# A change to a kernel

A Trainium2 kernel in Tile. Each change is traced through the code before it is run; then its result is given, and at the end why.

## The inputs

From the reference program:

~~~python
D_MODEL = 2048
BATCH = 1
SEQ = 256
DEPTH = 1
HEAD_DIM = 128
ATTN_GROUPS = ((128, 1), (512, 4), (2048, 16))
N_GROUPS = 3
ATTN_HEADS_PER_GROUP = 8
ATTN_QKV_WIDTH = N_GROUPS * ATTN_HEADS_PER_GROUP * HEAD_DIM
ATTN_OUT_WIDTH = ATTN_HEADS_PER_GROUP * HEAD_DIM
HGRN_HEADS = 8
HGRN_KEY_DIM = 128
HGRN_VAL_DIM = 128
HGRN_WIDTH = HGRN_HEADS * HGRN_KEY_DIM
HGRN_CHUNK = 64
ROPE_THETA = 10000.0
NORM_EPS = 1e-6
D_FF = -(-8 * D_MODEL // (3 * 256)) * 256
IN_COLS = 3 * ATTN_QKV_WIDTH + 4 * HGRN_WIDTH + 2 * D_MODEL
kernel_name = "hybrid_dilated_attn_hgrn2_gated_block"
_drawn_inputs = setup_inputs
def setup_inputs(seed: int = 0) -> dict:
    key = jax.random.key(seed)
    ks = jax.random.split(key, 16)
    f32 = jnp.float32
    def w(k, shape, fan_in):
        return jax.random.normal(k, shape, f32) * (fan_in ** -0.5)
    def gain(k, shape):
        return 1.0 + 0.02 * jax.random.normal(k, shape, f32)
    return {
        "x": jax.random.normal(ks[0], (BATCH, SEQ, D_MODEL), f32),
        "w_in": w(ks[1], (DEPTH, D_MODEL, IN_COLS), D_MODEL),
        "w_attn_branch": w(ks[2], (DEPTH, ATTN_OUT_WIDTH, D_MODEL), ATTN_OUT_WIDTH),
        "w_hgrn_branch": w(ks[3], (DEPTH, HGRN_HEADS * HGRN_VAL_DIM, D_MODEL), HGRN_HEADS * HGRN_VAL_DIM),
        "w_mix_out": w(ks[4], (DEPTH, D_MODEL, D_MODEL), D_MODEL),
        "hgrn_lower_bounds": 0.1 * jax.random.normal(ks[5], (DEPTH + 1, HGRN_WIDTH), f32),
        "hgrn_norm_gain": gain(ks[6], (DEPTH, HGRN_HEADS * HGRN_VAL_DIM)),
        "norm_mix_pre": gain(ks[7], (DEPTH, D_MODEL)),
        "norm_mix_post": gain(ks[8], (DEPTH, D_MODEL)),
        "w_ffn_gate_up": w(ks[9], (DEPTH, D_MODEL, 2 * D_FF), D_MODEL),
        "w_ffn_down": w(ks[10], (DEPTH, D_FF, D_MODEL), D_FF),
        "norm_ffn_pre": gain(ks[11], (DEPTH, D_MODEL)),
        "norm_ffn_post": gain(ks[12], (DEPTH, D_MODEL)),
    }
def setup_inputs(seed=0):
    import zlib
    import numpy as np
    out = dict(_drawn_inputs(seed))
    spreads = {}
    factors = {'hgrn_lower_bounds': 5.505,
     'hgrn_norm_gain': 3.56,
     'norm_mix_post': 3.467,
     'norm_ffn_pre': 3.494,
     'norm_ffn_post': 5.042}
    for name, (base, spread) in spreads.items():
        noise = np.random.default_rng([zlib.crc32(name.encode()), seed]).standard_normal(out[name].shape)
        drawn = base * np.exp(spread * noise) if base else spread * noise
        out[name] = __import__('jax').numpy.asarray(drawn.astype(out[name].dtype))
    for name, factor in factors.items():
        out[name] = (out[name] * factor).astype(out[name].dtype)
    return out
~~~

## The kernel

This version passes the check below. Parts that the changes do not touch are left out, as marked.

~~~python
from collections import deque
from contextlib import ExitStack
from itertools import product
import numpy as np
import concourse.bacc as bacc
import concourse.bass as bass
import concourse.tile as tile
from concourse import mybir
from concourse._compat import with_exitstack
from concourse.bass_utils import run_bass_kernel_spmd
from concourse.masks import make_identity
F32 = mybir.dt.float32
# ... lines 13 to 17 left out
P = 128
S = 256
D = 2048
KD = D // P
FF = 5632
KF = FF // P
# ... lines 24 to 28 left out
COL_Q, COL_K, COL_V = 0, 3072, 6144
COL_QR, COL_FR, COL_IR, COL_GR = 9216, 10240, 11264, 12288
COL_GA, COL_GB = 13312, 15360
H7 = (0, 1, 2)
PLAIN = [(m, 0) for m in range(KD // 2)]
GATE_UP = [(3, 0), (4, 0), (0, 1), (5, 0), (1, 1), (6, 0), (2, 1), (7, 0)]
FOUR = [(4, 0), (0, 1), (5, 0), (1, 1), (6, 0), (2, 1), (3, 1), (7, 0)]
MIX = [
    [(2, 0), (3, 0), (4, 0), (0, 1), (5, 0), (6, 0), (1, 1), (7, 0)],
    [(2, 0), (3, 0), (0, 1), (4, 0), (1, 1), (5, 0), (6, 0), (7, 0)],
]
GATE_UP3 = [(3, 0), (4, 0), (0, 2), (5, 0), (1, 1), (6, 0), (2, 2), (7, 0)]
# ... lines 41 to 48 stand in the diff
        self.xs, self.evac = xs, evac
        self.pre, self.mid, self.post = pre, mid, post
        self.per = 4 if kind == "W" else 2
        self.width = 1024 // self.per
        self.steps = nk // self.per
        self.banks = None
class Wide:
    def __init__(self, w, cols, order, xs, seven, evac, flip, prep=None, pre=None, mid=None,
                 turn=None, halves=False):
        self.w, self.cols, self.order, self.xs, self.seven = w, cols, order, xs, seven
        self.evac, self.flip, self.prep, self.pre, self.mid = evac, flip, prep, pre, mid
        self.turn, self.halves, self.post = turn, halves, None
        self.last7 = max((i for i, (m, s) in enumerate(order) if s), default=None)
        self.bank, self.open, self.rest = {}, set(), None
class Joined:
    def __init__(self, first, second):
        self.parts, self.n = (first, second), first.shape[-1]
    def __getitem__(self, at):
        rows, c = at
# ... lines 68 to 71 left out
def tile_hybrid_block(ctx: ExitStack, tc: tile.TileContext, t, out):
    nc = tc.nc
    PSUM = bass.MemoryType.PSUM
    cpool = ctx.enter_context(tc.tile_pool(name="cpool", bufs=1, reuse_waits="tile"))
    stream = ctx.enter_context(tc.tile_pool(name="stream", bufs=1, reuse_waits="tile"))
    rpool = ctx.enter_context(tc.tile_pool(name="rpool", bufs=1, reuse_waits="tile"))
    hpool = ctx.enter_context(tc.tile_pool(name="hpool", bufs=1, reuse_waits="tile"))
    accp = ctx.enter_context(tc.tile_pool(name="accp", bufs=4, space=PSUM))
    auxp = ctx.enter_context(tc.tile_pool(name="auxp", bufs=4, space=PSUM))
    ctx.enter_context(tc.manual_schedule())
    serial = [0]
    def nm(s):
        serial[0] += 1
        return f"{s}_{serial[0]}"
    def rslot(s):
        return rpool.tile([P, 1024], F32R, tag="r", bufs=16, name=nm(s))
    def hslot(s):
        return hpool.tile([P, 2, 512], F32, tag="h", bufs=4, name=nm(s))
    def aux():
        return auxp.tile([P, 512], F32, tag="aux", name=nm("aux"))
    def acc_bank():
        return accp.tile([P, 512], F32, tag="acc", name=nm("acc"))
    def p3(s, dtype, n, bufs, tag=None):
        return wide_pool[-1].tile([P, n], dtype, tag=tag or s, bufs=bufs, name=nm(s))
# ... lines 96 to 99 left out
    def rsqrt_mean(dst, ss, n, bias=None):
# ... lines 101 to 103 left out
        nc.scalar.activation(y, ss, AF.Ln, scale=1.0 / n, bias=bias[0])
        nc.scalar.activation(y, y, AF.Exp, scale=-0.5)
# ... lines 106 to 111 left out
        nc.vector.scalar_tensor_tensor(
            out=dst, in0=a, scalar=1.5, in1=y, op0=OP.add, op1=OP.mult
# ... lines 114 to 132 left out
    r1c = cpool.tile([P, 2], F32, name="r1c")
# ... lines 134 to 138 left out
    dram = ctx.enter_context(
        tc.tile_pool(name="dram", bufs=1, space=bass.MemoryType.DRAM, reuse_waits="tile")
    )
    ph1 = ExitStack()
    kp = ph1.enter_context(tc.tile_pool(name="kp", bufs=1, reuse_waits="tile"))
    amask = kp.tile([P, 2, 512], F32, name="amask")
# ... lines 145 to 148 left out
    ph0 = ExitStack()
    wide_pool = [ph0.enter_context(tc.tile_pool(name="p0", bufs=1, reuse_waits="tile"))]
    cs = wide_pool[0].tile([P, 2, S], F32, name="cs")
    gainr = []
    fp = []
# ... lines 154 to 160 stand in the diff
        ph0.close()
        wide_pool.pop()
        fp.append(ph1.enter_context(tc.tile_pool(name="fp", bufs=1, reuse_waits="tile")))
        attnT.append(Split("attnT", 8))
        recT.append(Split("recT", 8))
    blocks, chunks, wides, steps = [], [], [], []
    items_pre = {}
    items, slots, loaded = [], [], [0]
    def add(*args, **kw):
        b = Block(*args, **kw)
        blocks.append(b)
        for c in range(b.steps):
            j = len(chunks)
            if c % 2 == 0:
# ... lines 175 to 191 stand in the diff
        wides.append(b)
        for i in range(len(b.order)):
            n = len(steps)
            slots.append(lambda n=n: load_wide(n))
            items.append((steps, n, len(slots) - 1))
            steps.append([b, i, None, None])
# ... lines 198 to 201 left out
    def raw_slot():
        return stream.tile([P, 2048], F32, tag="raw", bufs=N_RAW, name=nm("raw"))
    def load_pair(j):
        raw = raw_slot()
        for i in range(2):
            b, c = chunks[j + i][:2]
            dst = chunks[j + i][2] = raw[:, i * 1024 : (i + 1) * 1024]
            rows = b.per * P
            src = b.w[c * rows : (c + 1) * rows, b.col : b.col + b.width]
            nc.sync.dma_start(
                dst.rearrange("p (k c) -> p k c", k=b.per),
                src.rearrange("(k p) c -> p k c", p=P),
            )
    def load_wide(n, pieces=None):
        b, i = steps[n][:2]
        m, by7 = b.order[i]
        if steps[n][2] is None:
            steps[n][2] = raw_slot()
        raw = steps[n][2]
        if by7 == 2:
            pieces = ((0, (1,)), (1, (0, 1)))
            nc.sync.dma_start(raw[:, :512], pre[n][:, :512])
        for g, ks in pieces or ((0, (0, 1)), (1, (0, 1))):
            at = g * 1024 + ks[0] * 512
            src = b.w[
                (2 * m + ks[0]) * P : (2 * m + ks[-1] + 1) * P, b.cols[g] : b.cols[g] + 512
            ]
            nc.sync.dma_start(
                raw[:, at : at + 512 * len(ks)].rearrange("p (k c) -> p k c", k=len(ks)),
                src.rearrange("(k p) c -> p k c", p=P),
            )
    pre, pre_in = {}, {}
    def weight_sums(jobs):
        def pieces(n):
            b, i = steps[n][:2]
            m = b.order[i][0]
            return [
                b.w[(2 * m + k) * P : (2 * m + k + 1) * P, b.cols[g] : b.cols[g] + 512]
                for g, k in product(range(2), repeat=2)
            ]
        def copy(n, lo):
            if lo == 0:
                pre[n] = dram.tile([P, 2048], F32, name=nm("presum"))
            r = pieces(n)
            for at, q in ((1, 0), (2, 0), (0, 1), (3, 3))[lo : lo + 2]:
                nc.gpsimd.dma_start(pre[n][:, at * 512 : (at + 1) * 512], r[q])
        def add(n, to, src):
            nc.gpsimd.dma_start(pre[n][:, to * 512 : (to + 1) * 512], src, accum_op=OP.add)
        stages = (
            (lambda n: copy(n, 0), lambda n: copy(n, 2)),
            (lambda n: add(n, 1, pieces(n)[1]), lambda n: add(n, 2, pieces(n)[2])),
            (lambda n: add(n, 0, pre[n][:, 1024:1536]),),
            (lambda n: add(n, 3, pre[n][:, :512]),),
        )
        for at in range(len(jobs) + 3):
            for lag in (3, 2, 1, 0):
                for part in stages[lag]:
                    if 0 <= at - lag < len(jobs):
                        part(jobs[at - lag])
# ... lines 261 to 284 stand in the diff
            n = items[i][1]
            if n in pre:
                pre_in[n] = sum_slot()
# ... lines 288 to 294 stand in the diff
            nc.gpsimd.tensor_copy(beats, ahead[:, 1023:1024])
            for q in work:
                advance(q)
    def split(i):
        if i < len(items):
            kind, n = items[i][:2]
            (split_wide if kind is steps else split_chunk)(n)
    def prepare(i):
        split(i + AHEAD)
        fetch_sums(i + AHEAD + 2)
        if i + AHEAD < len(items):
            load_upto(items[i + AHEAD][2] + N_RAW)
    def multiply(i):
        kind, n = items[i][:2]
        if kind is chunks:
            multiply_chunk(n)
            return
        b, c = steps[n][:2]
# ... lines 313 to 320 left out
    def wslot():
        return stream.tile([P, 2048], F32R, tag="w", bufs=N_SPLIT, name=nm("w"))
    def split_chunk(j):
        raw, w = chunks[j][2], wslot()
        chunks[j][3:] = wh, wl = w[:, :1024], w[:, 1024:]
        nc.scalar.activation(wh, raw, AF.Copy)
        nc.vector.tensor_sub(wl, raw, wh.bitcast(F32))
    def split_first(n, at):
        b, i, raw = steps[n][:3]
        if steps[n][3] is None:
            steps[n][3] = wslot(), p3("wl", F32R, 2048, 3)
        hi, lo = steps[n][3]
        c = slice(at * 512, (at + 1) * 512)
        nc.scalar.activation(hi[:, c], raw[:, c], AF.Copy)
        nc.vector.tensor_sub(lo[:, c], raw[:, c], hi[:, c].bitcast(F32))
    def multiply_chunk(j, sides=(0, 1)):
        b, c = chunks[j][:2]
        wh, wl = (w.rearrange("p (k c) -> p k c", k=b.per) for w in chunks[j][3:])
        if b.banks is None:
            b.banks = [acc_bank() for _ in range(2)]
        for s in sides:
            if s == 1 and c == 0 and b.mid:
                b.mid()
            for kk in range(b.per):
                k = b.per * c + kk
                first, last = k == 0, k == b.nk - 1
                xh, xl, both = b.xs(k)
# ... lines 348 to 355 left out
                pair = [(b.banks[s], h, both), (b.banks[s][:, :S], l, xh)]
                for i, (ps, x, y) in enumerate(pair if k % 2 == 0 else pair[::-1]):
                    mm(ps, x, y, first and i == 0, last and i == 1)
    def split_wide(n):
# ... lines 360 to 363 left out
        if (b, i) == spare:
            hi, lo = (Joined(below("spare"), below("spare")[:, :512]) for _ in range(2))
# ... lines 366 to 370 left out
        hi, lo = wslot(), p3("wl", F32R, 2048, 3)
# ... lines 372 to 398 left out
        steps[n][3] = hi, lo, high, low
# ... lines 400 to 410 left out
        def prod(key, x, w, j, last=False):
# ... lines 412 to 488 left out
    def pair_sums(src, out, slot, pairs=H7):
# ... lines 490 to 502 left out
    class Split:
        def __init__(self, s, nk, slot=rslot):
# ... lines 505 to 507 left out
        def __call__(self, k):
            x = self.slots[k // 2]
            both = self.flat[k // 2][:, k % 2 * 512 : k % 2 * 512 + 512]
# ... lines 511 to 528 left out
        def turned(self, src, n0, n):
            for i in range(n):
                ps = aux()
                for kk in range(2):
                    for b in range(2):
                        at = kk * S + b * P
                        c = (2 * i + kk) * P
                        nc.tensor.transpose(ps[:, at : at + P], src[:, b, c : c + P], ident)
# ... lines 537 to 539 left out
    def transpose_in(src, gcol, dst, c, apart=False):
        ps = []
        for k in (2 * c, 2 * c + 1):
# ... lines 543 to 545 left out
            for b in range(2):
                nc.tensor.transpose(
                    ps[-1][:, b * P : (b + 1) * P],
                    src[k // 4][:, b, (k % 4) * P : (k % 4 + 1) * P],
                    ident,
                )
        def high(kk):
            k = 2 * c + kk
            nc.scalar.activation(dst(k)[0], ps[kk], AF.Copy, scale=gcol[:, k : k + 1])
# ... lines 555 to 563 left out
    def row_broadcast(dst, rc):
        ds = [small("diag", P, 2) for _ in range(2)]
# ... lines 566 to 570 left out
        ps = aux()
        for b in range(2):
            mm(ps[:, b * P : (b + 1) * P], ones[:, :P], ds[b], True, True)
        yield
        nc.scalar.activation(dst, ps[:, :S], AF.Copy)
# ... lines 576 to 582 stand in the diff
            try:
                next(q[0])
            except StopIteration:
                q.popleft()
                return
    def flush(q):
        while q:
            advance(q)
    tick, beat = [0], [0]
    def advance_lanes():
        tick[0] += 1
        for lane in lanes:
            if lane is lanes[1] and not lane and queue:
                lane.append(attention())
            advance(lane)
    def flush_lanes():
        while queue or any(lanes):
            advance_lanes()
    xt = [hslot("x") for _ in range(4)]
    xv = t["x"][0].rearrange("(b p) c -> p b c", p=P)
    xT = Split("xT", KD)
    def load_x(j, lo=0, hi=512):
        nc.sync.dma_start(xt[j][:, :, lo:hi], xv[:, :, j * 512 + lo : j * 512 + hi])
    def sumsq(dst, pieces):
        for j, x in enumerate(pieces):
# ... lines 608 to 613 left out
    def add_parts(dst, ss):
        nc.vector.tensor_reduce(
            dst, ss.rearrange("p (b j) -> p b j", b=2), op=OP.add, axis=mybir.AxisListType.X
        )
    def opening():
        ss, s2 = small("ss"), small("s2")
        yield from sumsq(ss, xt)
        gainr.append(rslot("gainr").bitcast(F32))
# ... lines 622 to 624 left out
        rsqrt_mean(r1c, s2[:, :2], D)
        ready.add("r1c")
# ... lines 627 to 630 left out
        for _ in range(24):
# ... lines 632 to 638 left out
        for _ in range(2):
# ... lines 640 to 658 left out
    def keep_warm(n):
        ps = aux()
        for _ in range(n):
            mm(ps, warm[:, :P], warm, True, True)
    def start():
        keep_warm(WARM)
# ... lines 665 to 667 left out
        high, low = transpose_in(xt, colg, xT, 0, True)
# ... lines 669 to 672 left out
        keep_warm(BRIDGE)
# ... lines 674 to 677 left out
    def more_x(c):
        if 0 < c < KD // 2 - 1:
            transpose_in(xt, colg, xT, c + 1)
        if c == 2:
            lanes[1].append(pair_sums(xT, x7, lambda: rslot("so"), range(4)))
    fT, staysT, movesT, gN, iN = {}, {}, {}, {}, {}
    def turned_inputs():
        planes = {}
        for half, name in product(range(2), "fq"):
            planes[name, half] = rslot("planes").bitcast(U16)
            for z in range(2):
                c = slice(z * 512, (z + 1) * 512)
                nc.sync.dma_start_transpose(
                    planes[name, half][:, z * 1024 : (z + 1) * 1024].rearrange("p (n t) -> p n t", n=4),
                    waits[name, half][:, c],
# ... lines 693 to 699 left out
        def join(copy, half, z, to, c, plane):
            copy(
                to.bitcast(U16).rearrange("p (h t z) -> p z h t", h=4, z=2)[:, z],
                plane[:, z * 1024 : (z + 1) * 1024]
                .rearrange("p (h c t) -> p c h t", h=4, c=2)[:, c],
# ... lines 705 to 710 stand in the diff
                for c in range(2):
                    join(nc.scalar.copy, half, z, f[:, c * 512 : (c + 1) * 512], c, planes["f", half])
                for c, to in enumerate((stays, moves)):
                    join(nc.vector.tensor_copy, half, z, to[:, 512:], c, planes["q", half])
                yield
            by_head = f.rearrange("p (c h t) -> p h c t", c=2, h=4)
            for h in range(4):
                g = 4 * half + h
                nc.vector.tensor_scalar(
                    by_head[:, h], by_head[:, h], lb1[:, g : g + 1], lb[:, g : g + 1],
                    op0=OP.mult, op1=OP.add,
                )
# ... lines 723 to 729 stand in the diff
        keys = ((0, 0), (0, 1), (1, 0), (1, 1))
        if b.rest:
            for key in keys:
                complete(b, key)
            yield
        for key in keys:
            then(key, b.rest[key] if b.rest else b.bank[key])
# ... lines 737 to 739 left out
    def stored(names, func):
        def ev(b):
            def then(key, src):
                s, g = key
                e = b.rest[key]
                nc.scalar.activation(e, src, func, scale=r1c[:, s : s + 1])
                if names[g] not in waits:
                    waits[names[g]] = dram.tile([S, 512], F32, name=nm("waits"))
                nc.scalar.dma_start(waits[names[g]][s * P : (s + 1) * P, :], e)
            return totals(b, then)
        return ev
    def planes_stored(names, func, then_table=None):
        def ev(b):
            while "r1c" not in ready:
                yield
            for key in ((0, 0), (0, 1), (1, 0), (1, 1)):
                complete(b, key)
            for s, g in product(range(2), repeat=2):
                yield
                e, flat = b.rest[s, g], (ptile("flat") if s else amask[:, g, :]).bitcast(U16)
                nc.scalar.activation(e, e, func, scale=r1c[:, s : s + 1])
                nc.scalar.activation(
                    flat.rearrange("p (z c) -> p z c", z=2),
                    e.bitcast(U16).rearrange("p (c z) -> p z c", z=2), AF.Copy,
                )
                if names[g] not in waits:
                    waits[names[g]] = dram.tile([S, 1024], U16, name=nm("waits"))
                nc.scalar.dma_start(waits[names[g]][s * P : (s + 1) * P, :], flat)
            yield
            if then_table:
                nc.scalar.preload_act_table_set(then_table)
        return ev
    def evac_i(b):
        def then(key, src):
            s, g = key
            if s == 0:
                iN[g] = hslot("v")
            nc.scalar.activation(iN[g][:, s, :], src, AF.Copy, scale=r1c[:, s : s + 1])
        return totals(b, then)
    def evac_g(b):
        def then(key, src):
            s, g = key
            if s == 0:
                gN[g] = hslot("g")
            d = gN[g][:, s, :]
            nc.scalar.activation(d, src, AF.Silu, scale=r1c[:, s : s + 1])
            nc.vector.tensor_mul(d, d, gainr[0][:, g * 512 : (g + 1) * 512])
        return totals(b, then)
    def nslot(s):
        return fslot(s).rearrange("p (b c) -> p b c", b=2)
    def fetch(dst, key, rows, **sizes):
        nc.sync.dma_start(dst, waits[key].rearrange(rows, **sizes))
    def fetch_values(half):
        for g in range(3):
            vN[half, g] = nslot("v")
            fetch(vN[half, g], ("v", g, half), "(j two) c -> j two c", two=2)
    def fetch_gate(key, slot):
        def go():
            gates[key] = slot("gate")
# ... lines 799 to 810 stand in the diff
                nc.scalar.activation(w[o : o + 64], src[n : n + 64], AF.Copy)
            yield
            u = src
            nc.vector.tensor_mul(u, src, by_rows(cos, 2))
            nc.vector.tensor_mul(w, w, by_rows(sin, 2))
# ... lines 816 to 838 stand in the diff
                        mm(ps[:, P * (g + 1) : P * (g + 2)], q[:, h, own], k[:, h, own], True, True)
            yield
            ps, ms = [], []
            for par in range(2):
                p, m = ptile("p"), small("m")
                nc.vector.tensor_tensor_reduce(
                    out=p, in0=scores[par], in1=amask[:, par, :], scale=1.0, scalar=3e38,
                    op0=OP.add, op1=OP.min, accum_out=m[:, 0:1],
                )
                nc.scalar.activation(p, p, AF.Exp, scale=-1.0, bias=m[:, 0:1], accum_out=m[:, 1:2])
# ... lines 849 to 856 left out
            banks = [aux(), aux()]
            for c, (par, p) in product(range(4), enumerate(ps)):
                at = c % 2 * S + par * P
                nc.tensor.transpose(
                    banks[c // 2][:, at : at + P], p[:, c * P : (c + 1) * P], ident
                )
            yield
            for p, bank in zip(ps, banks):
                nc.scalar.activation(p, bank, AF.Copy)
            yield
            o = aux()
            for c in range(2):
                mm(o[:, :S], vN[half, 0][:, c, hs], ps[0][:, c * S : (c + 1) * S], c == 0, False)
            for c, par in product(range(2, 4), range(2)):
# ... lines 871 to 881 stand in the diff
        ov = o[:, :S].rearrange("p (two j) -> p two j", two=2)
        def high():
            nc.scalar.activation(hi.rearrange("p (j two) -> p two j", two=2), ov, AF.Copy)
        def low():
            nc.vector.tensor_sub(
                lo.rearrange("p (j two) -> p two j", two=2), ov,
                attnT[0].f32(k).rearrange("p (j two) -> p two j", two=2),
            )
        return [high, low]
    def recurrence(half):
        f, stays, moves, g = fT[half], staysT[half], movesT[half], gN[half]
        keys = moves[:, :512], stays[:, :512]
        queries = stays[:, 512:], moves[:, 512:]
        def strided(x, at, *dims):
            x = x[:, :]
            return bass.AP(
                tensor=x.tensor, offset=x.offset + at, ap=[list(x.ap[0])] + [list(d) for d in dims]
# ... lines 899 to 903 left out
        at, ends = (fslot(n) for n in ("at", "end"))
        hl = fp[0].tile([P, 1024], F32R, tag="f", bufs=N_F, name=nm("hl"))
        hl = [(hl[:, :512], hl[:, 512:])]
        nc.gpsimd.memset(at, 0.0)
        hold[0] = True
        if half == 0:
            nc.vector.tensor_copy(onesr, ones)
        for c in range(2):
            nc.vector.tensor_scalar(keys[c], chunk(f, c), -1.0, 1.0, op0=OP.mult, op1=OP.add)
        used, end = 0, f
        def high(c, n):
            nc.scalar.activation(hl[c][0], ends[:, n * 512 : (n + 1) * 512], AF.Copy)
        def low(c, n):
            nc.vector.tensor_sub(
                hl[c][1], ends[:, n * 512 : (n + 1) * 512], hl[c][0].bitcast(F32)
            )
        def added(c):
            ps = aux()
            for n in range(2):
                mm(ps, onesr, hl[c][n], n == 0, n == 1)
            return ps
        def on_diagonal(c, ps):
            nc.vector.copy_predicated(
                at[:, c * 512 : (c + 1) * 512].rearrange("p (e t) -> p e t", e=4),
                ident[:, None, :].to_broadcast([P, 4, P]).bitcast(I32),
                ps.rearrange("p (e t) -> p e t", e=4),
            )
        yield
        for c in range(2):
# ... lines 933 to 939 stand in the diff
        for c in range(2):
            nc.vector.tensor_mul(queries[c], queries[c], chunk(f, c))
        low(1, 1)
        yield
# ... lines 944 to 955 left out
        hold[0] = False
        yield
        yield
        for lev, w in enumerate((*LEVELS, 64)):
# ... lines 960 to 974 left out
            for x, l, r, c in ((keys[1], slice(0, w), 1, 1), (queries[0], slice(w, 2 * w), 0, 0)):
# ... lines 976 to 1009 left out
        for h in range(4):
            hs = slice(h * P, (h + 1) * P)
            mm(ps[:, hs], keys[0][:, hs], queries[1][:, hs], True, True)
        for h in range(4):
            hs = slice(h * P, (h + 1) * P)
            nc.tensor.transpose(turned_at[:, hs], at[:, hs], ident)
# ... lines 1016 to 1020 left out
        v = iN[half]
        o = [aux(), aux()]
        for h in range(4):
            hs = slice(h * P, (h + 1) * P)
            mm(o[0][:, hs], a0[:, hs], v[:, 0, hs], True, True)
            mm(o[1][:, hs], a2[:, hs], v[:, 0, hs], True, False)
            mm(o[1][:, hs], at[:, 512 + h * P : 512 + (h + 1) * P], v[:, 1, hs], False, True)
        yield
        ss, rr = small("ss"), small("rr")
        for i in range(2):
            junk = ptile("junk")
            for h in range(4):
                hs = slice(h * P, (h + 1) * P)
                nc.scalar.activation(
                    junk[:, hs], o[i][:, hs], AF.Square,
# ... lines 1036 to 1040 left out
        rt = fslot("rt").rearrange("p (b c) -> p b c", b=2)
        for i in range(2):
            for h in range(4):
                hs = slice(h * P, (h + 1) * P)
                nc.vector.scalar_tensor_tensor(
                    out=rt[:, i, hs], in0=o[i][:, hs], scalar=rr[:, 4 * i + h : 4 * i + h + 1],
                    in1=g[:, i, hs], op0=OP.mult, op1=OP.mult,
# ... lines 1048 to 1050 left out
        for j in range(2):
            ps = aux()
            for h in range(2):
                for i in range(2):
                    hs = slice((2 * j + h) * P, (2 * j + h + 1) * P)
                    nc.tensor.transpose(
                        ps[:, h * S + i * P : h * S + (i + 1) * P], rt[:, i, hs], ident
                    )
            recT[0].put(2 * half + j, ps.rearrange("p (h t) -> p h t", h=2))
# ... lines 1060 to 1074 stand in the diff
        def go(banks):
            part[j] = rslot("part").bitcast(F32).rearrange("p (b c) -> p b c", b=2)
            for i in range(2):
                nc.vector.tensor_mul(part[j][:, i, :], banks[i], gates["r", j][:, i, :])
                yield
        return go
    def evac_attn_branch(j):
        def go(banks):
            if not yT:
                yT.append(Split("yT", KD))
            y = gates["a", j]
            for i in range(2):
                nc.vector.tensor_mul(y[:, i, :], banks[i], y[:, i, :])
                nc.vector.tensor_add(y[:, i, :], y[:, i, :], part[j][:, i, :])
                yield
            turns.append(yT[0].turned(y, 2 * j, 2))
        return go
    zg, hx, gpost, zss = {}, {}, [], []
    h_t, hT = {}, []
    def begin_mix():
        flush(evacs)
        nc.scalar.preload_act_table_set("natural_log_exp_and_others")
        zss.append(small("zss"))
        for j in range(2):
            gpost.append(rslot("gpost").bitcast(F32))
# ... lines 1100 to 1103 left out
        for j in range(4):
            hx[j] = rslot("hx").bitcast(F32).rearrange("p (b c) -> p b c", b=2)
# ... lines 1106 to 1111 left out
    def mix_gain(j, i, b):
        if j not in zg:
            zg[j] = hslot("zg")
# ... lines 1115 to 1127 left out
    def residual(j, lo=0, hi=512, sides=(0, 1), spread=True):
# ... lines 1129 to 1140 left out
    def turn_side(m, s):
# ... lines 1142 to 1148 left out
        for kk in range(2):
            k = 2 * m + kk
            nc.scalar.activation(
                hT[0](k)[0][:, t], ps[:, kk * P : (kk + 1) * P], AF.Copy,
                scale=colg[:, 16 + k : 17 + k],
# ... lines 1154 to 1243 left out
    def end_phase1():
        ph1.close()
        p3 = ctx.enter_context(tc.tile_pool(name="p3", bufs=1, reuse_waits="tile"))
        wide_pool.append(p3)
    act_t, h7 = [], {}
    def turn_act(u):
        flat, turned = u
# ... lines 1251 to 1267 left out
        act_t.append(dram.tile([P, 1024], F32, name=nm("acts")))
# ... lines 1269 to 1289 left out
        for key in ((0, 0), (0, 1), (1, 0), (1, 1)):
# ... lines 1291 to 1330 left out
    def down_gain(j, i, b):
        if i == 0:
            fz[j] = rslot("fz").bitcast(F32).rearrange("p (b c) -> p b c", b=2)
# ... lines 1334 to 1347 left out
    def so_far_of(ss, i):
        b = small("base")
        nc.vector.tensor_reduce(
            b[:, 0:1], ss[:, 4 * i : 4 * i + 3], op=OP.add, axis=mybir.AxisListType.X
        )
        nc.vector.tensor_scalar(b[:, 0:1], b[:, 0:1], 1.0 / D, EPS, op0=OP.mult, op1=OP.add)
# ... lines 1354 to 1356 left out
    def finish(i, j):
# ... lines 1358 to 1365 left out
        def store(j, lo=0, hi=512, eng=nc.sync):
            z = fz[j][:, i, lo:hi]
            nc.vector.scalar_tensor_tensor(
                out=z, in0=z, scalar=r3, in1=h_t[j][:, i, lo:hi], op0=OP.mult, op1=OP.add
            )
            eng.dma_start(out[0, i * P : (i + 1) * P, j * 512 + lo : j * 512 + hi], z)
        if i == 1:
            ps, z = aux(), fz[0][:, i, :]
            mm(ps, ident, h_t[0][:, i, :], True, False)
        rsqrt_mean(r3, sq, D, bases[i])
        if i == 1:
# ... lines 1377 to 1388 stand in the diff
        store(1)
# ... lines 1390 to 1398 stand in the diff
            advance_lanes()
    def begin_wides():
        flush(lanes[0])
        flush(evacs)
        while 1 not in h7:
            advance(lanes[1])
    def more_y(c):
        if c == 3:
            lanes[1].append(y_sums())
    def y_sums():
# ... lines 1409 to 1417 stand in the diff
    early = [
        ("g", "g", COL_GR, 512),
        (("q", 0), ("q", 1), COL_QR, 512),
        (("f", 0), ("f", 1), COL_FR, 512),
# ... lines 1422 to 1427 stand in the diff
    for n, (k0, k1, col, step) in enumerate(early):
        ev = {
            "i": evac_i, "g": evac_g,
# ... lines 1431 to 1458 stand in the diff
                       lambda k: yT[0].after(turns)(k), lambda m: y7[m], evac_mix, j == 0,
                       pre=begin_mix if j == 0 else None)
        if j == 0:
            wides[-1].post = lambda c: flush(turns) if c == 1 else None
    together = len(items) - 2
    w = t["w_ffn_gate_up"][0]
    spare = None
# ... lines 1466 to 1472 stand in the diff
        add_wide_block(t["w_ffn_down"][0], (1024 * j, 1024 * j + 512), DOWN[j], act,
                       lambda m: a7[m], evac_down, j % 2 == 1, prep=prep_act,
                       pre=begin_down if j == 0 else None, turn=3 if j == 0 else None)
# ... lines 1476 to 1484 stand in the diff
    load_wide(0, ((1, (0,)), (1, (1,))))
    loaded[0] = 1
    for j in range(1, 4):
        if j < 3:
# ... lines 1489 to 1491 left out
    load_upto(AHEAD + N_RAW - 1)
    for i in range(len(items)):
        kind, n, _ = items[i]
        b, c = kind[n][:2]
        wide = kind is steps
        if wide:
            now[0] = b
        if c == 0 and b.pre:
            b.pre()
        if not wide and n in items_pre:
            items_pre[n]()
        if together <= i < together + 5:
            if i == together:
                flush(evacs)
# ... lines 1506 to 1513 left out
        if b.post:
            b.post(c)
        advance(evacs)
        if wide and c == b.turn:
            flush(evacs)
            turned.append(turn_act(turns.popleft()))
        advance(turned)
        for _ in range(2):
            if turns and type(turns[0]) is not tuple:
# ... lines 1523 to 1526 left out
        if c == (len(b.order) if wide else b.steps) - 1:
            evacs.append(b.evac(b if wide else b.banks))
# ... lines 1529 to 1547 left out
def _tables():
# ... lines 1549 to 1554 left out
    amask = np.full((P, 2, 512), 1e30, np.float32)
# ... lines 1556 to 1568 left out
def kernel(**inputs):
# ... lines 1570 to 1576 left out
    for name, a in arrays.items():
        args[name] = nc.dram_tensor(
# ... lines 1579 to 1585 left out
~~~

## The check

Each version is built for the chip and then run in the instruction-level simulator with its race detector on. The run must end, and the outputs must be finite and agree with the reference within bounds. A version can fail by a data race, a semaphore race, a deadlock, NaN or inf, wrong values, a read of memory that it has not written, or a refusal by the build. The simulator fills memory that was never written with NaN and refuses most reads of bytes that still belong to an earlier tile. Tile gives a tile its slot at its first write; tiles of one tag take their slots in the order in which the code first writes them, while other ready work may be reordered; a deadlock over slots is found when the kernel is built. The race detector takes semaphore waits and drains, with what follows from them, as order. Queue order serves between TensorE's matmuls and transposes, except in the row-tile case below; on another engine it does not order a compute instruction's write after an earlier compute instruction's read, whatever the distance. It also counts as data races, when nothing orders them, two engines on one PSUM bank and 32-partition quadrant, reads included; two matmuls from different row tiles of one tiling mode into one bank and quadrant; and two Pool instructions in which different Q7 cores both read or both write the same 16 partitions, the cores being counted from each operand's start partition. A wait on an engine's compute instruction covers its earlier compute instructions. Most reads of SBUF or PSUM bytes last written under another tensor's name are refused, padding included.

## Change 1, to the kernel above

~~~diff
--- before.py
+++ after.py
@@ -41,8 +41,9 @@
 GATE_UP4 = [(4, 0), (5, 0), (0, 2), (6, 0), (1, 1), (2, 2), (3, 1), (7, 0)]
 GATE_UP5 = [(5, 0), (6, 0), (0, 2), (2, 2), (1, 1), (4, 2), (3, 1), (7, 0)]
 DOWN = [[(m, m in by7) for m in range(KF // 2)] for by7 in (range(4, 20, 3), (2, 4, 7, 10, 13, 16, 18))]
-PAUSE, QUIET, BESIDE = (96, 138), 9, (166, 181)
-N_F, N_RAW, N_SPLIT, AHEAD, WARM, BRIDGE = 17, 3, 3, 2, 8, 2
+ADDING, QUIET, FETCH, BESIDE = 36, 10, 12, (112, 116, 159, 163)
+SETS = (10, 5, 5, 4, 4)
+N_F, N_RAW, N_SPLIT, AHEAD, WARM, BRIDGE = 16, 3, 3, 2, 8, 2
 class Block:
     def __init__(self, kind, w, nk, col, xs, evac, pre=None, mid=None, post=None):
         self.kind, self.w, self.nk, self.col = kind, w, nk, col
@@ -154,7 +155,7 @@
     def fslot(s):
         return fp[0].tile([P, 1024], F32, tag="f", bufs=N_F, name=nm(s))
     def ptile(s):
-        pool, n = (wide_pool[-1], 2) if wide_pool else (fp[0], 5)
+        pool, n = (wide_pool[-1], 2) if wide_pool else (fp[0], 7)
         return pool.tile([P, 512], F32, tag="p", bufs=n, name=nm(s))
     def end_phase0():
         flush(evacs)
@@ -175,17 +176,14 @@
                 slots.append(lambda j=j: load_pair(j))
             items.append((chunks, j, len(slots) - 1))
             chunks.append([b, c, None, None, None])
-    def add_wide(w, nk, col, xs, ev, post=None):
-        for i in range(2):
-            add("W", w, nk, col + 256 * i, xs, both_halves(ev, i), post=post if i == 0 else None)
-    def both_halves(ev, i):
+    def both_halves(ev):
         def go(banks):
             s = ptile("sum").rearrange("p (h t) -> p h t", h=2)
             for n, ps in enumerate(banks):
                 nc.scalar.activation(s[:, n, :], ps[:, S:], AF.Copy)
             for n, ps in enumerate(banks):
                 nc.vector.tensor_add(s[:, n, :], ps[:, :S], s[:, n, :])
-            yield from ev(i, s)
+            yield from ev(s)
         return go
     def add_wide_block(*args, **kw):
         b = Wide(*args, **kw)
@@ -261,24 +259,25 @@
                     yield
             yield
             yield
-    def weight_sums_beside(jobs):
+    def weight_sums_beside(jobs, slot):
         for n in jobs:
-            x = [fslot("pre") for _ in range(2)]
+            x = [slot("pre") for _ in range(2)]
             b, i = steps[n][:2]
             m = b.order[i][0]
             r = [x[g][:, c * 512 : (c + 1) * 512] for g, c in ((0, 1), (0, 0), (1, 0), (1, 1))]
             for q, (g, k) in enumerate(product(range(2), repeat=2)):
                 rows = slice((2 * m + k) * P, (2 * m + k + 1) * P)
                 nc.gpsimd.dma_start(r[q], b.w[rows, b.cols[g] : b.cols[g] + 512])
-                if q % 2:
+            for _ in range(4):
+                yield
+            for at, (to, by) in enumerate(((2, 0), (0, 1), (1, 2), (3, 1))):
+                nc.vector.tensor_add(r[to], r[to], r[by])
+                if at % 2:
                     yield
-            yield
-            for to, by in ((2, 0), (0, 1), (1, 2), (3, 1)):
-                nc.gpsimd.tensor_add(r[to], r[to], r[by])
-                yield
             pre[n] = dram.tile([P, 2048], F32, name=nm("presum"))
             for g in range(2):
                 nc.gpsimd.dma_start(pre[n][:, g * 1024 : (g + 1) * 1024], x[g])
+            for _ in range(3):
                 yield
     def fetch_sums(i):
         if i < len(items) and items[i][0] is steps:
@@ -288,7 +287,7 @@
                 nc.sync.dma_start(pre_in[n], pre[n][:, 512:])
     def ahead_of_time(i):
         kind, n = items[i][:2]
-        busy = n // 8 < QUIET if kind is steps else not PAUSE[0] <= n < PAUSE[1]
+        busy = n // 8 < QUIET if kind is steps else n < ADDING
         work = [q for q, at in zip(beside, BESIDE) if i >= at] + [back] * busy
         if any(work):
             ahead = items[i + 3][0][items[i + 3][1]][2]
@@ -576,7 +575,7 @@
     def by_rows(row, n):
         return row[:, None, :].to_broadcast([P, n, S])
     evacs, turns, lanes, queue = deque(), deque(), [deque(), deque()], deque()
-    back, beside, turned, hold, gathers = deque(), (deque(), deque()), deque(), [False], []
+    back, beside, turned, hold, gathers = deque(), [deque() for _ in BESIDE], deque(), [False], []
     ready = set()
     def advance(q):
         if q:
@@ -705,6 +704,7 @@
             )
         while not fp:
             yield
+        nc.sync.dma_start(amask, t["amask"])
         for half in range(2):
             f, stays, moves = fT[half], staysT[half], movesT[half] = [fslot(n) for n in ("f", "st", "mv")]
             for z in range(2):
@@ -723,7 +723,6 @@
             lanes[0].append(recurrence(half))
             for _ in range(11):
                 yield
-        nc.sync.dma_start(amask, t["amask"])
     def totals(b, then):
         while "r1c" not in ready:
             yield
@@ -799,12 +798,13 @@
             fetch(gates[key], key, "(b p) c -> p b c", p=P)
         return go
     qkT, vN = {}, {}
-    def evac_rope(key, tab, then=None):
+    def evac_rope(kind, pair, g, tab, then=None):
         cos = tabs[:, tab, :]
         sin = tabs[:, tab + 1, :]
-        def ev(i, src):
-            if i == 0:
-                qkT[key] = fslot("qk").rearrange("p (h t) -> p h t", h=4)
+        def ev(src):
+            if kind == "q":
+                both = fslot("qk").rearrange("p (z h t) -> p z h t", z=2, h=2)
+                qkT["q", pair, g], qkT["k", pair, g] = both[:, 0], both[:, 1]
             yield
             w = ptile("w").rearrange("p (h t) -> p h t", h=2)
             for o, n in ((0, 64), (64, 0)):
@@ -816,23 +816,24 @@
             if not then:
                 yield
             nc.vector.tensor_add(
-                qkT[key][:, 2 * i : 2 * i + 2, :].rearrange("p h (two j) -> p h two j", two=2),
+                qkT[kind, pair, g].rearrange("p h (two j) -> p h two j", two=2),
                 u.rearrange("p h (j two) -> p h two j", two=2),
                 w.rearrange("p h (j two) -> p h two j", two=2),
             )
-            if i == 1 and then:
+            if then:
                 then()
         return ev
-    attnT, recT, heads = [], [], ([], [])
+    attnT, recT = [], []
     def attention():
         while queue:
-            half, h = queue.popleft()
-            hs = slice(h * P, (h + 1) * P)
+            pair, h = queue.popleft()
+            half, head = pair // 2, 2 * pair + h
+            hs = slice(head % 4 * P, (head % 4 + 1) * P)
             scores = [aux(), aux()]
             for par, ps in enumerate(scores):
                 own = slice(par * P, (par + 1) * P)
                 for g in range(3):
-                    q, k = qkT["q", half, g], qkT["k", half, g]
+                    q, k = qkT["q", pair, g], qkT["k", pair, g]
                     if g == 0:
                         mm(ps[:, :S], q[:, h, own], k[:, h, :], True, True)
                     else:
@@ -871,11 +872,10 @@
                 at = c % 2 * S + par * P
                 mm(o[:, par * P : (par + 1) * P], vN[half, c - 1][:, par, hs],
                    ps[1][:, at : at + P], False, c == 3)
-            heads[half].append(h)
-            if half == 0 and len(heads[0]) == 4:
+            if head == 3:
                 fetch_values(1)
             yield
-            for part in attended(4 * half + h, o):
+            for part in attended(head, o):
                 part()
     def attended(k, o):
         hi, lo, _ = attnT[0](k)
@@ -933,7 +933,7 @@
             nc.vector.tensor_mul(chunk(ends, c), queries[c], keys[c])
         high(0, 0)
         yield
-        hl.append([fp[0].tile([P, 512], F32R, tag="p", bufs=5, name=nm("hl")) for _ in range(2)])
+        hl.append([fp[0].tile([P, 512], F32R, tag="p", bufs=7, name=nm("hl")) for _ in range(2)])
         low(0, 0)
         high(1, 1)
         yield
@@ -1060,15 +1060,6 @@
             yield
         ready.add(("rec", half))
     gates = {}
-    def evac_gate(key):
-        def go(banks):
-            d = gates[key] = hslot("gate")
-            for i in range(2):
-                nc.scalar.activation(
-                    d[:, i, :], banks[i], AF.Sigmoid, scale=r1c[:, i : i + 1]
-                )
-                yield
-        return go
     yT = []
     part = {}
     def evac_rec_branch(j):
@@ -1377,12 +1368,10 @@
             d = small("diag", P, 2)
             nc.scalar.activation(d, ident, AF.Copy, scale=r3)
             mm(ps, d, z, False, True)
-            store(1)
-            store(2, eng=nc.scalar)
-            store(3, 0, 256)
-            store(3, 256, 512, nc.scalar)
             nc.scalar.activation(z, ps, AF.Copy)
             nc.scalar.dma_start(out[0, P:, :512], z)
+            for j, lo, hi in ((1, 0, 512), (2, 0, 512), (3, 0, 256), (3, 256, 512)):
+                store(j, lo, hi)
             return
         store(0, 0, 128)
         store(0, 128, 512, nc.scalar)
@@ -1390,9 +1379,9 @@
         store(2, eng=nc.scalar)
         store(3)
     w_in = t["w_in"][0]
-    def start_attention(half):
+    def start_attention(pair):
         def go():
-            queue.extend((half, h) for h in range(4))
+            queue.extend((pair, h) for h in range(2))
         return go
     def begin_branches():
         while ("rec", 1) not in ready:
@@ -1409,9 +1398,10 @@
         while not {0, 1} <= yT[0].there:
             yield
         yield from pair_sums(yT[0], y7, lambda: rslot("so"), (0, 1))
-    def make_room(c):
+    def last_heads(c):
         if c == 2:
-            flush(evacs)
+            flush_lanes()
+        if c == 3:
             for q in beside:
                 flush(q)
             end_phase1()
@@ -1422,6 +1412,7 @@
         (("r", 0), ("r", 1), COL_GB, 512),
         (("r", 2), ("r", 3), COL_GB + 1024, 512),
         (("a", 0), ("a", 1), COL_GA, 512),
+        (("a", 2), ("a", 3), COL_GA + 1024, 512),
     ]
     early += [(("v", g, 0), ("v", g, 1), COL_V + 1024 * g, 512) for g in range(3)]
     early += [("i", "i", COL_IR, 512)]
@@ -1431,28 +1422,25 @@
             "q": planes_stored((k0, k1), AF.Silu, "sigmoid_and_others"),
             "f": planes_stored((k0, k1), AF.Sigmoid),
         }.get(k0[0]) or stored((k0, k1), AF.Copy if k0[0] == "v" else AF.Sigmoid)
-        add_wide_block(w_in, (col, col + step), FOUR if n in (4, 6, 8) else GATE_UP if n else PLAIN, xT,
+        add_wide_block(w_in, (col, col + step), FOUR if n in (4, 6, 9) else GATE_UP if n else PLAIN, xT,
                        lambda m: x7[m], ev, n % 2 == 0, mid=more_x if n == 0 else None, halves=n == 0)
-    for half in range(2):
-        for g in range(3):
-            c = 1024 * g + 512 * half
-            add_wide(w_in, KD, COL_Q + c, xT, evac_rope(("q", half, g), 0),
-                     post=(lambda c: end_phase0() if c == 2 else None) if half == g == 0 else None)
-            if g == 2 and half == 0:
-                items_pre[len(chunks)] = lambda: fetch_values(0)
-            add_wide(w_in, KD, COL_K + c, xT, evac_rope(("k", half, g), 2,
-                     start_attention(half) if g == 2 else None))
-    for j in range(6):
+    for pair, g in product(range(4), range(3)):
+        c = 1024 * g + 256 * pair
+        if (pair, g) == (0, 2):
+            items_pre[len(chunks)] = lambda: fetch_values(0)
+        add("W", w_in, KD, COL_Q + c, xT, both_halves(evac_rope("q", pair, g, 0)),
+            post=(lambda c: end_phase0() if c == 2 else None) if pair == g == 0 else None)
+        add("W", w_in, KD, COL_K + c, xT, both_halves(
+            evac_rope("k", pair, g, 2, start_attention(pair) if g == 2 else None)))
+    for j in range(8):
         key, slot = (("r", j), nslot) if j < 4 else (("a", j - 4), hslot)
-        items_pre[len(chunks) + 12 + 2 * j] = fetch_gate(key, slot)
-    for j in range(2, 4):
-        add("N", w_in, KD, COL_GA + 512 * j, xT, evac_gate(("a", j)))
+        items_pre[len(chunks) - FETCH + 2 * j] = fetch_gate(key, slot)
     for j in range(4):
         add("N", t["w_hgrn_branch"][0], 8, 512 * j, lambda k: recT[0](k), evac_rec_branch(j),
             pre=begin_branches if j == 0 else None)
     for j in range(4):
         add("N", t["w_attn_branch"][0], 8, 512 * j, lambda k: attnT[0](k), evac_attn_branch(j),
-            pre=flush_lanes if j == 0 else None, post={0: make_room, 1: more_y}.get(j))
+            post={0: last_heads, 1: more_y}.get(j))
     for j in range(2):
         last_mix = len(wides)
         add_wide_block(t["w_mix_out"][0], (1024 * j, 1024 * j + 512), MIX[j],
@@ -1466,7 +1454,7 @@
     add_wide_block(w, (0, FF), PLAIN, lambda k: hT[0](k), None, evac_first, True, mid=more_h)
     spare = wides[-1], 0
     for j in range(1, 11):
-        add_wide_block(w, (512 * j, FF + 512 * j), (GATE_UP4 if j > 1 else GATE_UP3) if j < 5 else GATE_UP5, lambda k: hT[0](k),
+        add_wide_block(w, (512 * j, FF + 512 * j), (GATE_UP4 if j > 1 else GATE_UP3) if j < 3 else GATE_UP5, lambda k: hT[0](k),
                        lambda m: h7[m], evac_ffn, j % 2 == 0,
                        pre=begin_wides if j == 1 else None, turn=1)
     for j in range(2):
@@ -1476,9 +1464,12 @@
     wides[len(early) - 1].pre = lambda: turned.append(turned_inputs())
     wides[-3].post = lambda c: fetch_act(c // 2) if c in (1, 3) else None
     kept = [n for n, (b, i, *_) in enumerate(steps) if b.order[i][1] == 2]
-    back.append(weight_sums(kept[:14] + kept[23:]))
+    kept = deque(kept)
+    share = [[kept.popleft() for _ in range(n)] for n in SETS]
+    back.append(weight_sums(share[0]))
     for n, q in enumerate(beside):
-        q.append(weight_sums_beside(kept[14:23][5 * n : 5 * n + 5]))
+        slot = fslot if BESIDE[n] > 140 else lambda s: rslot(s).bitcast(F32)
+        q.append(weight_sums_beside(share[1 + n], slot))
     load_x(0, 0, 256)
     load_wide(0, ((0, (0,)), (0, (1,))))
     load_x(0, 256, 512)
~~~

### Trace

**1. Diff, hunk by hunk.**
- Constants: `PAUSE` gives way to `ADDING`/`FETCH`; `BESIDE` has four starts; `SETS` is new; `N_F` goes 17 to 16.
- `ptile` and the late `hl` tile: tag `p` goes 5 to 7.
- `add_wide` goes; `both_halves` passes one 256-column block.
- `weight_sums_beside`: a `slot` argument, adds on Vector, different yields.
- `ahead_of_time`: a new busy range; `beside` becomes a list.
- `amask` load moves ahead of the joins.
- `evac_rope`, `attention`, `start_attention`: two-head pairs; q and k share one `f` tile.
- `evac_gate` goes; gates a2, a3 go through DRAM and are fetched.
- `finish`: the stores move behind the diag path, on sync.
- `make_room` becomes `last_heads`; `flush_lanes` moves.
- `early` has one more block; `FOUR` at 4, 6, 9; GATE_UP5 begins at j=3.

**2. Space.** An `f` tile is 4096 bytes, a `p` tile 2048. Before: 17*4096 + 5*2048 = 79872. After: 16*4096 + 7*2048 = 79872. The pool does not grow. The printed `hl` allocation under tag `p` also says 7, so the tag is consistent.

**3. Item numbers.** The `early` list has 11 blocks of 8 steps: items 0 to 87. W blocks have 16/4 = 4 chunks, and 24 blocks make chunks 0 to 95, items 88 to 183. The hgrn branch is items 184 to 199 and the attention branch 200 to 215.

**4. Do the presum shares cover every order entry with 2?** j=1 has 2, j=2 has 2, j=3..10 have 3 each: 28. `SETS` adds to 10+5+5+4+4 = 28, and the five shares match four `beside` deques plus `back`. No step is left without `pre[n]`.

**5. Does `back` finish?** Its printed loop yields about 8 times per `at`, with 13 values: about 104. Busy items are up to 80 wide steps and 36 chunks: 116. It fits by the printed numbers; the first call's item is left out.

**6. Do the beside jobs finish?** A job yields 4+2+3 = 9 times. Set 0 runs from item 112 to about 157, set 1 from 116 to 161, set 2 from 159 to 195, set 3 from 163 to 199. `last_heads(3)` flushes leftovers before `end_phase1()`. Sets 0 and 1 use rslots, since 112 and 116 are below 140; sets 2 and 3 use fslots.

**7. Is the Vector sum right?** r[0]=w00, r[1]=w01, r[2]=w10, r[3]=w11. The adds give w00+w10, w00+w01, then r[1]=w01+w00+w10, then r[3] all four. The sequence is the old one. Operands are fp32 in SBUF, starting at partition 0, so legal on Vector with no quadrant mismatch. The rslot bytes are written by the DMA under this tile's name before the add, and only DMA and Vector touch them. Tile makes the Pool-queue stores wait for Vector.

**8. Rope, first pair.** `both` is [P,2,2,256]; the q block creates it, k follows in `evacs`. Source is [P,2,256]; destination `qkT[kind,pair,g]` is [P,2,256], and each half is fully written. Block columns are COL_Q + 1024g + 256*pair, so pair 3 covers 768 to 1023. Head = 2*pair+h, and `hs` uses head%4 in `vN[half]`. For pair 3, h=1: head 7, half 1, slice 384:512. Correct.

**9. Values.** `vN[0]` is fetched at chunk 16; its DRAM was stored in earlier wides. `head == 3` is met after head 3's matmuls are issued, before pair 2 starts. `fetch_values(1)` comes in time.

**10. `amask`.** `planes_stored` uses it as staging for blocks 1 and 2. `turned_inputs` is appended at block 10 and waits for `fp`, filled near item 90. The load follows those staging stores in program order, and Tile orders the write after their reads. Attention starts after item 111. The mask is there before the first score.

**11. Gates.** `early` writes `("a",2)` and `("a",3)` with Sigmoid. Fetches are at chunks 84, 86, ... 98. Tag `h` has 4 slots; iN and gN hold four. Half 0's two free when its recurrence ends, serving a0 and a1 at items 180 and 182. For a2 at chunk 96, `b.pre()` runs before `items_pre`, and `begin_branches` drains the recurrence first. That closes the `h` count.

**12. Attention branch reads.** Block 0 reads k=2c, 2c+1. `flush_lanes()` runs after c=2, before c=3 reads heads 6 and 7. Are heads 4 and 5 written by item 202? Pair 2 queues near item 162, at roughly six yields a head: about item 174. `post` precedes the next multiply, so k=6, 7 are safe.

**13. Does removing `flush(evacs)` leave an evacuation using `fp`?** `evac_rec_branch(3)` is appended at item 199, yields twice, and ends on the advance of item 202. `end_phase1()` is at item 203. No `f` gate is read after the close.

**14. Tag `r`, 16 slots, items 112 to 161.** xT holds 8 and the beside sets 4. Planes are joined by about item 107. attnT pairs 0 and 1 take 2, recT half 0 takes 2: 16. Would recT half 1 arrive before 161? Recurrences run one after the other from about item 93. By the printed yields and the level loop each takes some 40 items, so half 1 ends near 173. It is full but not over; the loop's lines are left out.

**15. Tag `f`, 16 slots.** Near 116: half 0's f/stays/moves 3, at/end 2, half 1's 3, values 3, pair 0's qk 3, pair 1's first 1: 15. Near 124 end and hl are past their last printed use. Near 164: recurrence 1's four, values 3, pair 2's 3, pair 3's 1, beside 4: 15. Near 172 a gate and another qk arrive as pair 2 ends: up to 17 if recurrence 1 still keeps all four and pair 2 is not through. At 180 without the recurrence: values 3, qk 3, beside 4, gates 4 = 14. The hidden pace of recurrence 1 decides whether a slot cycle forms; the printed lines establish none.

**16. `finish`.** `z` is overwritten by the copy of `ps` after the matmul that reads it; Tile orders Scalar after TensorE. Stores 1, 2 and 3 cover columns 512 to 2047 once. `store` has its own `j`, so the loop name harms nothing.

**17. Weighing.** Indices, sums, masks and lifetimes close. The riskiest new access is the rslot and fslot use by `weight_sums_beside`. Its r count is held by the 9-yield job and the 112/116 starts, its f count by the early end of pair 2. The remaining exposure is a build-time slot deadlock around items 150 to 180, possible but not shown. The forecast is a pass.

Verdict before the run: it passes the check (chance of passing: 70 in 100).

### Result

The version passed the check. It also gave the right result on a Trainium2 chip.

## Why change 1 passed

A near version produced NaN or inf:

~~~text
NonfiniteError: amask_105 has 150 nan elements, 0.2288818359375%
~~~

From that version to this one:

~~~diff
--- before.py
+++ after.py
@@ -42,6 +42,6 @@
 GATE_UP5 = [(5, 0), (6, 0), (0, 2), (2, 2), (1, 1), (4, 2), (3, 1), (7, 0)]
 DOWN = [[(m, m in by7) for m in range(KF // 2)] for by7 in (range(4, 20, 3), (2, 4, 7, 10, 13, 16, 18))]
-ADDING, QUIET, FETCH, BESIDE = 36, 10, 12, (114, 118, 166, 181)
-SETS = (10, 5, 5, 5, 3)
+ADDING, QUIET, FETCH, BESIDE = 36, 10, 12, (112, 116, 159, 163)
+SETS = (10, 5, 5, 4, 4)
 N_F, N_RAW, N_SPLIT, AHEAD, WARM, BRIDGE = 16, 3, 3, 2, 8, 2
 class Block:
@@ -705,4 +705,5 @@
         while not fp:
             yield
+        nc.sync.dma_start(amask, t["amask"])
         for half in range(2):
             f, stays, moves = fT[half], staysT[half], movesT[half] = [fslot(n) for n in ("f", "st", "mv")]
@@ -723,5 +724,4 @@
             for _ in range(11):
                 yield
-        nc.sync.dma_start(amask, t["amask"])
     def totals(b, then):
         while "r1c" not in ready:
~~~

The tight place is `amask`. `planes_stored` borrows `amask[:, g, :]` as U16 staging for its first row half, and attention later adds the same bytes as an fp32 mask. The code's rule is that the mask load must be issued before the first mask read. Tile orders accesses as they are issued, so a read issued earlier gets the staged bits.

Here `nc.sync.dma_start(amask, t["amask"])` stands right after `while not fp: yield`, about item 90. The scores of pair 0 can start only after item 111.

In the near version the load came after both halves. By the printed lines that is 2 + 11 yields twice, 26 in all, so it was issued near item 116 if `turned` moves once per item. The last k block of pair 0 ends at item 111. Its evacuation queues the heads about item 114, and the mask read follows one yield after the scores, about 115.

The message fits. 150 is 0.2288818359375% of 65536, one `amask[:, par, :]` of 128 by 512: halves of floats read as fp32, some of them NaN.

Before the change, attention waited for all twelve blocks of a half, to item 127, while the load came about item 108. The exact items rest partly on left-out pacing lines.

The trace in hindsight. The forecast was right. Step 10 decided the tied risk: it put the load after the staging stores and before pair 0's scores. It did not ask whether the old place would have been too late, and step 17 ranked the presum slots as riskiest instead. The result settles the open doubts of steps 14 and 15: no slot cycle formed on tags `r` and `f`. Both steps rested on left-out lines and guesses, such as "each takes some 40 items"; step 5 left the first call's item open, and step 12's pace of "roughly six yields a head" crosses left-out lines too.

To carry over. When a change starts a consumer earlier and its table's bytes were borrowed as staging, count the yields to the reload and to the first read, and check that the reload is issued first.
